# A change to a kernel

A Trainium2 kernel in Tile for eight cores. Each change is traced through the code before it is run; then its result is given, and at the end why.

## The inputs

From the reference program:

~~~python
D_MODEL = 1024
BATCH = 1
SEQ = 256
DEPTH = 2
HEAD_DIM = 64
ROPE_THETA = 10000.0
Q_BLOCK = 128
MLA_HEADS = 4
MLA_NOPE = 64
MLA_ROPE = 32
MLA_V = 64
MLA_Q_LORA = 256
MLA_KV_LORA = 128
MOBA_HEADS = 6
MOBA_BLOCK = 256
MOBA_TOPK = 3
MOBA_Q_CHUNK = 32
DIL_HEADS = 6
DIL_PAIRS = ((128, 1), (512, 4), (2048, 16))
MLA_W = MLA_HEADS * MLA_V
MOBA_W = MOBA_HEADS * HEAD_DIM
DIL_W = DIL_HEADS * HEAD_DIM
MIX_W = MLA_W + MOBA_W + DIL_W
SPLITS = (MLA_Q_LORA, MLA_KV_LORA, MLA_ROPE, 3 * MOBA_W, 3 * DIL_W)
N_IN = sum(SPLITS)
N_EXPERTS = 64
N_GROUPS = 8
EXP_PER_GROUP = N_EXPERTS // N_GROUPS
TOP_K = 2
D_EXPERT = 256
MOE_BLOCK = 128
ALPHA = (2 * DEPTH) ** 0.25
BETA = (8 * DEPTH) ** -0.25
LN_EPS = 1e-5
RMS_EPS = 1e-6
kernel_name = "hymba_mla_moba_dilated_grouped_moe"
_drawn_inputs = setup_float32
def setup_float32(seed: int = 0) -> dict:
    key = jax.random.key(0)
    ks = jax.random.split(key, 17)
    def nrm(k, shape, scale):
        return jax.random.normal(k, shape, jnp.float32) * scale
    x = nrm(ks[0], (BATCH, SEQ, D_MODEL), 1.0)
    col = jnp.concatenate([
        jnp.ones((MLA_Q_LORA + MLA_KV_LORA + MLA_ROPE + 2 * MOBA_W,), jnp.float32),
        jnp.full((MOBA_W,), BETA, jnp.float32),
        jnp.ones((2 * DIL_W,), jnp.float32),
        jnp.full((DIL_W,), BETA, jnp.float32)])
    w_in = nrm(ks[1], (DEPTH, D_MODEL, N_IN), D_MODEL ** -0.5) * col
    mla_q_norm = 1.0 + nrm(ks[2], (DEPTH, MLA_Q_LORA), 0.02)
    mla_w_uq = nrm(ks[3], (DEPTH, MLA_Q_LORA, MLA_HEADS * (MLA_NOPE + MLA_ROPE)), MLA_Q_LORA ** -0.5)
    mla_kv_norm = 1.0 + nrm(ks[4], (DEPTH, MLA_KV_LORA), 0.02)
    kv_col = jnp.tile(jnp.concatenate([jnp.ones((MLA_NOPE,), jnp.float32), jnp.full((MLA_V,), BETA, jnp.float32)]), MLA_HEADS)
    mla_w_ukv = nrm(ks[5], (DEPTH, MLA_KV_LORA, MLA_HEADS * (MLA_NOPE + MLA_V)), MLA_KV_LORA ** -0.5) * kv_col
    w_out = nrm(ks[6], (DEPTH, MIX_W, D_MODEL), MIX_W ** -0.5 * BETA)
    ln1_g = 1.0 + nrm(ks[7], (DEPTH, D_MODEL), 0.02)
    ln1_b = nrm(ks[8], (DEPTH, D_MODEL), 0.02)
    router_w = nrm(ks[9], (D_MODEL, N_EXPERTS), D_MODEL ** -0.5)
    router_b = nrm(ks[10], (N_EXPERTS,), 0.01)
    moe_w1 = nrm(ks[11], (DEPTH, N_EXPERTS, D_MODEL, D_EXPERT), D_MODEL ** -0.5)
    moe_w3 = nrm(ks[12], (DEPTH, N_EXPERTS, D_MODEL, D_EXPERT), D_MODEL ** -0.5)
    moe_w2 = nrm(ks[13], (DEPTH, N_EXPERTS, D_EXPERT, D_MODEL), D_EXPERT ** -0.5 * BETA)
    ln2_g = 1.0 + nrm(ks[14], (DEPTH, D_MODEL), 0.02)
    ln2_b = nrm(ks[15], (DEPTH, D_MODEL), 0.02)
    return {"x": x, "w_in": w_in, "mla_q_norm": mla_q_norm, "mla_w_uq": mla_w_uq,
            "mla_kv_norm": mla_kv_norm, "mla_w_ukv": mla_w_ukv, "w_out": w_out,
            "ln1_g": ln1_g, "ln1_b": ln1_b, "router_w": router_w, "router_b": router_b,
            "moe_w1": moe_w1, "moe_w3": moe_w3, "moe_w2": moe_w2,
            "ln2_g": ln2_g, "ln2_b": ln2_b}
def setup_float32(seed=0):
    import zlib
    import numpy as np
    out = dict(_drawn_inputs(seed))
    spreads = {}
    factors = {'mla_q_norm': 8.0, 'mla_kv_norm': 8.0}
    for name, (base, spread) in spreads.items():
        noise = np.random.default_rng([zlib.crc32(name.encode()), seed]).standard_normal(out[name].shape)
        drawn = base * np.exp(spread * noise) if base else spread * noise
        out[name] = __import__('jax').numpy.asarray(drawn.astype(out[name].dtype))
    for name, factor in factors.items():
        out[name] = (out[name] * factor).astype(out[name].dtype)
    return out
def setup_inputs():
    return {k: jnp.asarray(v).astype(jnp.bfloat16) for k, v in setup_float32(0).items()}
~~~

## The kernel

This version passes the check below. Parts that the changes do not touch are left out, as marked.

~~~python
import math
import ml_dtypes
import numpy as np
import concourse.bass as bass
import concourse.tile as tile
from concourse import mybir
BF = mybir.dt.bfloat16
F16 = mybir.dt.float16
F32 = mybir.dt.float32
U32 = mybir.dt.uint32
AF = mybir.ActivationFunctionType
OP = mybir.AluOpType
AX = mybir.AxisListType
ALPHA = 4 ** 0.25
NEG = -1e30
SLOTS = 64
WBUFS = 8
def input_shard_spec():
    c = ("core_a", "core_b", "hbm")
    return {
        "w_out": (None, c, None),
        "moe_w1": (None, c, None, None),
        "moe_w3": (None, c, None, None),
        "moe_w2": (None, c, None, None),
# ... lines 25 to 31 left out
    h = n // 2
    for j in range(h):
        m[j + h, j] = -1.0
        m[j, j + h] = 1.0
    return m
def _tables():
    eye = np.eye(128, dtype=np.float32)
    q = np.arange(256)[:, None]
    k = np.arange(256)[None, :]
    d = q - k
    causal = np.where(d >= 0, 0.0, NEG)
    cnt = ((d >= 0) & (d <= 128)).astype(int) + ((d >= 0) & (d % 4 == 0)) + ((d >= 0) & (d % 16 == 0))
    dil = np.where(cnt > 0, np.log(np.maximum(cnt, 1)) * 8.0, NEG)
    rot = np.zeros((128, 128), np.float32)
    rot[0:64, 0:64] = _rotm(64)
    rot[64:, 64:] = _rotm(64)
    per, sc = [], []
    for core in range(8):
        mla = core < 2
        bi = np.zeros((128, 128), np.float32) if mla else eye
        uk3 = np.zeros((128, 128), np.float32)
        if mla:
            for h in range(2):
                for i in range(32):
                    uk3[i, 64 * h + (i if i < 16 else i + 16)] = 1.0
        mk = causal if core < 5 else dil
        mask = np.concatenate([mk[0:128, 0:128], mk[128:256, 0:256]], axis=1).astype(np.float32)
        mhi = mask.astype(ml_dtypes.bfloat16).astype(np.float32)
        per.append(np.concatenate([bi, bi @ rot, uk3, uk3 @ rot, mhi, mask - mhi], axis=1))
        cs = np.zeros((2, 128, 256), np.float32)
        if mla:
            c, s = _rope(256, 32)
            for h in range(2):
                for half in range(2):
                    lo = 64 * h + 32 * half
                    cs[0, lo : lo + 16] = c.T
                    cs[1, lo : lo + 16] = s.T
        else:
            c, s = _rope(256, 64)
            cs[0] = np.concatenate([c.T] * 4)
            cs[1] = np.concatenate([s.T] * 4)
        a = np.zeros((128, 516), np.float32)
        a[:, 0] = 1.0 if mla else 0.0
        a[:, 1] = -0.5 if mla else 0.0
        a[:, 2] = 96 ** -0.5 if mla else 0.125
        a[:, 4:260] = cs[0]
        a[:, 260:516] = cs[1]
        sc.append(a)
    per = np.stack(per).astype(ml_dtypes.bfloat16)
    sc = np.stack(sc)
    triu = np.triu(np.ones((128, 128), np.float32), 1)
    sel = np.zeros((128, 2, 32), np.float32)
    selq = np.zeros((128, 128), np.float32)
    bones = np.zeros((128, 128), np.float32)
    for p in range(128):
        sel[p, 0, p % 16] = 1.0
        sel[p, 1, 16 + p % 16] = 1.0
        selq[(p // 16) % 4, p] = 1.0
        for r in range(128):
            if p // 64 == r // 64 and p % 16 == r % 16:
                bones[p, r] = 1.0 / 1024
    iota = np.tile(np.arange(64, dtype=np.float32), (128, 2))
    com = np.concatenate([eye, triu, selq, bones, iota, sel.reshape(128, 64)], axis=1).astype(ml_dtypes.bfloat16)
    return per, sc, com
def kernel(tc, ins, outs):
    nc = tc.nc
    out = outs[0]
    V, S, G, PE, SY = nc.vector, nc.scalar, nc.gpsimd, nc.tensor, nc.sync
    S.preload_act_table_set("natural_log_exp_and_others")
    per_np, sc_np, com_np = _tables()
    per_d = nc.inline_tensor(per_np)
    sc_d = nc.inline_tensor(sc_np)
    com_d = nc.inline_tensor(com_np)
    pid = SY.partition_id()
    nm = (pid + 6) // 8
    base = nm * 160 + nm * pid * 128 + 768 * ((pid + 3) // 8)
    stride_x = nm * 256
    with (
        tc.sbuf_pool(name="const", bufs=1) as cp,
        tc.sbuf_pool(name="work", bufs=1) as wp,
# ... lines 112 to 139 stand in the diff
        triu = com[:, 128:256]
        selq = com[:, 256:384]
        bonesb = com[:, 384:512]
        iota = com[:, 512:640]
# ... lines 144 to 213 stand in the diff
        oQ = [cp.tile([128, 1], F32 if l == 0 else BF, name=f"oQ{l}") for l in range(2)]
        for l in range(2):
            V.memset(oK[l][:], 1.0 / 128)
            V.memset(oQ[l][:], 1.0 / 256)
        pw = psum([128, 256])
        for _ in range(12):
            PE.matmul(pw[:], warm[:, 0:128], warm[:], start=True, stop=True)
        recvA = [[cp.tile([128, 1024], F32 if l == 0 else F16, name=f"recvA{l}{t}") for t in range(2)] for l in range(2)]
        recvB = cp.tile([128, 2, 1024], F16, name="recvB")
        recvG = [cp.tile([128, 2, 9], F16, name=f"recvG{l}") for l in range(2)]
        xT = cp.tile([128, 2048], F16, name="xT")
        xk = xT[:].rearrange("p (R k t a) -> p k t R a", R=8, k=8, t=2)
        xw = xT[:].rearrange("p (R k t a) -> p t k R a", R=8, k=8, t=2)
        for t in range(2):
            pt = psum([128, 8, 128], BF)
            for k in range(8):
                PE.transpose(pt[:, k], x_t[t][:, 128 * k : 128 * k + 128], ident)
# ... lines 231 to 236 stand in the diff
        identf = cp.tile([128, 128], F32, name="identf")
        G.tensor_copy(identf[:], ident)
        identf = identf[:]
        bonesf = cp.tile([128, 128], F32, name="bonesf")
        G.tensor_copy(bonesf[:], bonesb)
        bones = bonesf[:]
# ... lines 243 to 273 stand in the diff
            u["Nk"] = UNk[:].rearrange("p h i -> p (h i)")
            u["V"] = UV[:].rearrange("p h i -> p (h i)")
            us.append(u)
        lng = cp.tile([128, 8, 256], BF, name="lng")
# ... lines 278 to 287 stand in the diff
            PE.matmul(pt[:], ones[0:1, 0:32], rbr[:], start=True, stop=True)
            V.tensor_copy(rbf[:], pt[:])
            G.tensor_scalar(iota2[:], iota, -10000.0, None, OP.add)
        def flat(t):
            return t[:].rearrange("p t d -> p (t d)")
        nx = [0]
        def exchange(dst_t, dst, src_t, src, **kw):
            i = nx[0]
            nx[0] += 1
            rs, ls = tc.alloc_semaphore(f"xr{i}"), tc.alloc_semaphore(f"xl{i}")
            with tc.tile_critical(name=f"x{i}", done={(rs, 16): [dst_t], (ls, 16): [src_t]}):
                G.remote_dma_broadcast_einops(dst, src, remote_sem=rs, local_sem=ls, **kw)
        def layer_norm(recv, res, gi, l):
            hi = recv[0].dtype == F32
            sl = self32 if hi else sel
            pz = psum([128, 256])
            for j in range(4):
                for s in range(2):
                    qq = 2 * (j % 2) + s
# ... lines 307 to 323 stand in the diff
            xb = wp.tile([128, 256], BF if last else F16, name="xb", tag=f"xb{last}", bufs=2)
            xo = wp.tile([128, 256], F32, name="xo", tag="xo", bufs=2)
            outs_ = (xb,) if last else ((xo, xb) if gi == 0 else (xb, xo))
            for o in outs_:
                V.scalar_tensor_tensor(o[:], z[:], rs[:, 1:2], lng[:, 4 * gi + 2 + l], OP.mult, OP.add)
            return xo, xb
# ... lines 330 to 337 stand in the diff
                n = 32 if j == 3 else 128
# ... lines 339 to 344 stand in the diff
                Bh[j] = wp.tile([n, 256], F16, name=f"Bh{j}")
                if hi:
                    Bl[j] = wp.tile([n, 256], F16, name=f"Bl{j}")
                g = gg[0:n, j : j + 1]
                if j == 2:
                    pk = psum([128, 256])
                    PE.matmul(pk[:], oK[l][:], sq[2][:], start=True, stop=True)
                    SK = wp.tile([128, 256], F32, name="SK")
                    S.activation(SK[:], pk[:], AF.Ln, bias=eps[:, 0:1])
                    S.activation(SK[:], SK[:], AF.Exp, scale=expn)
                    if hi:
                        t2 = wp.tile([128, 256], F32, name="t2")
                        V.scalar_tensor_tensor(t2[:], pb[:], g, SK[:], OP.mult, OP.mult)
                        S.copy(Bh[2][:], t2[:])
                        V.tensor_tensor(Bl[2][:], t2[:], Bh[2][:], OP.subtract)
                    else:
                        V.scalar_tensor_tensor(Bh[2][:], pb[:], g, SK[:], OP.mult, OP.mult)
                elif hi:
                    S.activation(Bh[j][:], pb[:], AF.Copy, scale=g)
                    V.scalar_tensor_tensor(Bl[j][:], pb[:], g, Bh[j][:], OP.mult, OP.subtract)
                else:
                    V.tensor_scalar(Bh[j][:], pb[:], g, None, OP.mult)
            halves = (Bh, Bl) if hi else (Bh,)
            def acc(dst, terms):
                n = len(terms) * len(halves)
                i = 0
                for b in halves:
                    for lhs, j in terms:
                        PE.matmul(dst, lhs[0:32] if j == 3 else lhs, b[j][:], start=i == 0, stop=i == n - 1)
                        i += 1
            def rope(pr, nme):
                a = wp.tile([128, 512], F32, name="ra", tag="ra", bufs=2)
                c = wp.tile([128, 256], DT, name="rR", tag=f"{nme}R")
                V.tensor_tensor(a[:], pr[:].rearrange("p a b -> p (a b)"), cs, OP.mult)
                V.tensor_tensor(c[:], a[:, 0:256], a[:, 256:512], OP.add)
                return c
            pq = psum([128, 2, 256])
            acc(pq[:, 0], [(u["R"][0], 0), (u["R"][1], 1)])
            acc(pq[:, 1], [(u["Rr"][0], 0), (u["Rr"][1], 1)])
            qR = rope(pq, "q")
            pkk = psum([128, 2, 256])
            acc(pkk[:, 0], [(bI, 1), (uk3, 3)])
            acc(pkk[:, 1], [(bR, 1), (uk3r, 3)])
            kR = rope(pkk, "k")
            pn = psum([128, 2, 256])
            acc(pn[:, 0], [(u["N"][0], 0), (u["N"][1], 1)])
# ... lines 391 to 396 stand in the diff
                PE.matmul(pss[:, t : t + 1], sq[0][:, ts], oQ[l][:], start=True, stop=False)
                PE.matmul(pss[:, t : t + 1], sq[1][:, ts], oQ[l][:], start=False, stop=True)
            scq = wp.tile([128, 2], F32, name="scq")
# ... lines 400 to 471 stand in the diff
                PE.transpose(pt[:, c], x1[:, 128 * c : 128 * c + 128], identf)
            xr = wp.tile([128, 2, 4, 32], F32, name="xr")
            for c in range(2):
                o = xr[:, c].rearrange("p q (t a) -> p t q a", t=2)
                i = pt[:, c].rearrange("p (t q a) -> p t q a", t=2, q=4)
                if c:
                    V.tensor_copy(o, i)
                else:
                    S.copy(o, i)
            pl = psum([32, 64])
# ... lines 482 to 488 stand in the diff
            V.tensor_tensor(sb[:], s[:], rbf[:], OP.add)
            mx = wp.tile([32, 8, 8], F32, name="mx")
            for g in range(8):
                V.max(mx[:, g], sb[:, 8 * g : 8 * g + 8])
            gs = wp.tile([32, 8], F32, name="gs")
            V.tensor_tensor(gs[:], mx[:, :, 0], mx[:, :, 1], OP.add)
            gm = wp.tile([32, 4], F32, name="gm")
            V.tensor_reduce(gm[:, 0:1], gs[:], AX.X, OP.max)
            oh = wp.tile([32, 8], F32, name="ohg")
            V.tensor_scalar(oh[:], gs[:], gm[:, 0:1], None, OP.is_equal)
            t8 = wp.tile([32, 8], F32, name="t8")
            V.scalar_tensor_tensor(t8[:], oh[:], 1.0, mx[:, :, 1], OP.mult, OP.mult, accum_out=gm[:, 1:2])
            mk = wp.tile([32, 8, 8], F32, name="mk")
            V.scalar_tensor_tensor(mk[:].rearrange("p g e -> p (g e)"), sb[:], gm[:, 1:2], s[:], OP.is_ge, OP.mult)
            V.scalar_tensor_tensor(mk[:], mk[:], 1.0, oh[:].unsqueeze(2).broadcast_to([32, 8, 8]), OP.mult, OP.mult, accum_out=gm[:, 2:3])
            V.reciprocal(gm[:, 3:4], gm[:, 2:3])
            gt = wp.tile([32, 8, 9], F16, name="gt")
            V.tensor_copy(gt[:, :, 8], oh[:])
            V.tensor_scalar(gt[:, :, 0:8], mk[:], gm[:, 3:4], None, OP.mult)
            exchange(recvG[l], flat(recvG[l]), gt, gt[:].rearrange("p g e -> p (g e)"), rearrange="R (t a) (S e) -> S (R a) (t e)", sizes=dict(t=2, a=16, e=9))
        def moe(l):
            rg = recvG[l]
            m = rg[:, :, 8]
            pp1 = psum([128, 2])
            PE.matmul(pp1[:], triu, m, start=True, stop=True)
# ... lines 514 to 520 stand in the diff
                V.tensor_scalar(oh[:, t], iota2[:], pos[:, t : t + 1], None, OP.is_equal)
            px = psum([128, 8, SLOTS])
            for k in range(8):
                for t in range(2):
                    PE.matmul(px[:, k], recvB[:, t, 128 * k : 128 * k + 128], oh[:, t, 0:SLOTS], start=t == 0, stop=t == 1)
            xg = wp.tile([128, 8, SLOTS], F16, name="xg", tag="t2")
            S.copy(xg[:, 0:4], px[:, 0:4])
            V.tensor_copy(xg[:, 4:8], px[:, 4:8])
            y = big()
            def w13(pr):
                pa = psum([128, 2, 2, SLOTS])
                pb = psum([128, 2, 2, SLOTS])
                for which, pt in ((0, pa), (1, pb)):
                    for e2 in range(2):
                        wt = experts[l, 2 * pr + e2][which]
                        for mm in range(2):
                            for k in range(8):
                                PE.matmul(pt[:, e2, mm], wt[:, k, 128 * mm : 128 * mm + 128], xg[:, k], start=k == 0, stop=k == 7)
                sg = wp.tile([128, 2, 2, SLOTS], F32, name="sg", tag="sg", bufs=2)
                S.activation(sg[:], pa[:], AF.Exp, scale=-1.0)
                S.activation(sg[:], sg[:], AF.Ln, bias=eps[:, 2:3])
                S.activation(sg[:], sg[:], AF.Exp, scale=-1.0)
                return pa, pb, sg
            def act(pr, st):
                pa, pb, sg = st
                vb = wp.tile([128, 2, 2, SLOTS], F16, name="vb", tag="vb", bufs=2)
                V.tensor_tensor(vb[:], pb[:], Gt[:, 2 * pr : 2 * pr + 2].unsqueeze(2).broadcast_to([128, 2, 2, SLOTS]), OP.mult)
                ua = wp.tile([128, 2, 2, SLOTS], F16, name="ua", tag="ua", bufs=2)
                V.tensor_tensor(ua[:], sg[:], pa[:], OP.mult)
                hT = wp.tile([128, 2, 2, SLOTS], F16, name="hT", tag="hT", bufs=2)
                V.tensor_tensor(hT[:], ua[:], vb[:], OP.mult)
                return hT
            def w2(pr, hT):
                for hf in range(2):
                    for mm in range(2):
                        for e2 in range(2):
                            PE.matmul(
                                y[64 * e2 : 64 * e2 + 64, hf], hT[:, e2, mm], experts[l, 2 * pr + e2][2][:, mm, 512 * hf : 512 * hf + 512],
                                start=pr == 0 and mm == 0, stop=pr == 3 and mm == 1,
                            )
            st = w13(0)
            pG = psum([128, 8, SLOTS])
            for e in range(8):
                for t in range(2):
                    PE.matmul(pG[:, e], rg[:, t, e : e + 1].broadcast_to([128, 128]), oh[:, t, 0:SLOTS], start=t == 0, stop=t == 1)
            Gt = wp.tile([128, 8, SLOTS], F16, name="Gt", tag="SK")
            V.tensor_copy(Gt[:], pG[:])
            poh = psum([128, 2, 128], F16)
            for t in range(2):
                PE.transpose(poh[:, t], oh[:, t], ident16)
# ... lines 571 to 580 stand in the diff
            for t in range(2):
                part = wp.tile([128, 2048], F16, name="part", tag=f"part{t}")
                for hf in range(2):
                    pm = psum([128, 512])
                    PE.matmul(pm[:], ohT[:, t], yb[:, hf], start=True, stop=True)
                    if hf:
                        V.tensor_copy(part[:, 512:1024], pm[:])
                    else:
                        S.copy(part[:, 0:512], pm[:])
                exchange(recvA[1][t], recvA[1][t][:], part, part[:, 0:1024], rearrange="R (S a) f -> S (R a) f")
# ... lines 591 to 599 stand in the diff
                pt = psum([128, 2, 128], F16)
                for c in range(2):
                    PE.transpose(pt[:, c], x2b[:, 128 * c : 128 * c + 128], ident16)
                snd = wp.tile([128, 4, 2, 2, 16], F16, name="snd")
                for c in range(2):
                    o, i = snd[:, :, c].rearrange("p q t a -> p t q a"), pt[:, c].rearrange("p (t q a) -> p t q a", t=2, q=4)
                    if c:
                        S.copy(o, i)
# ... lines 608 to 613 stand in the diff
                exchange(recvO, recvO[:, 0:2048], x2b, x2b[:], repeat="R (g a) c -> S (R a) (g c)", sizes=dict(g=8, a=16))
                for t in range(2):
                    (SY if t else S).dma_start(out=out[0, 128 * t : 128 * t + 128, :], in_=recvO[:, 1024 * t : 1024 * t + 1024])
~~~

## The check

Each version is built for the chip and then run in the instruction-level simulator with its race detector on. The run must end, and the outputs must be finite and agree with the reference within bounds. A version can fail by a data race, a semaphore race, a deadlock, NaN or inf, wrong values, a read of memory that it has not written, or a refusal by the build. The simulator fills memory that was never written with NaN and refuses most reads of bytes that still belong to an earlier tile. Tile gives a tile its slot at its first write; tiles of one tag take their slots in the order in which the code first writes them, while other ready work may be reordered; a deadlock over slots is found when the kernel is built. The race detector takes semaphore waits and drains, with what follows from them, as order. Queue order serves between TensorE's matmuls and transposes, except in the row-tile case below; on another engine it does not order a compute instruction's write after an earlier compute instruction's read, whatever the distance. It also counts as data races, when nothing orders them, two engines on one PSUM bank and 32-partition quadrant, reads included; two matmuls from different row tiles of one tiling mode into one bank and quadrant; and two Pool instructions in which different Q7 cores both read or both write the same 16 partitions, the cores being counted from each operand's start partition. A wait on an engine's compute instruction covers its earlier compute instructions. Most reads of SBUF or PSUM bytes last written under another tensor's name are refused, padding included.

## Change 1, to the kernel above

~~~diff
--- before.py
+++ after.py
@@ -112,28 +112,44 @@
         tc.sbuf_pool(name="wexp", bufs=WBUFS) as wx,
         tc.psum_pool(name="ps", bufs=6) as pp,
         tc.psum_pool(name="psy", bufs=1) as py,
+        tc.manual_schedule(),
     ):
         def psum(shape, dt=F32):
             return pp.tile(shape, dt, name="ps", tag="ps")
         def big():
             return py.tile([128, 2, 512], F32, name="big", tag="big")
         w1s = [None, None]
-        def load_win(l, eng):
-            w = wp.tile([128, 8, 416], BF, name="w1in", tag="w1in")
+        def win_job(l, w, j, eng):
             src = ins["w_in"][l].rearrange("(k p) n -> p k n", p=128)
-            for j in (2, 0, 1):
-                eng.dma_start(out=w[:, :, 128 * j : 128 * j + 128], in_=src[:, :, bass.ds(base + 128 * j + stride_x * j, 128)])
-            eng.dma_start(out=w[:, :, 384:416], in_=src[:, :, 384:416])
-            w1s[l] = w
+            if j == 3:
+                return eng.dma_start(out=w[:, :, 384:416], in_=src[:, :, 384:416])
+            return eng.dma_start(out=w[:, :, 128 * j : 128 * j + 128], in_=src[:, :, bass.ds(base + 128 * j + stride_x * j, 128)])
         com = cp.tile([128, 704], BF, name="com")
         S.dma_start(out=com[:, 0:128], in_=com_d[:, 0:128])
         x_t = [wp.tile([128, 2048], BF, name="x_t", tag=f"part{t}") for t in range(2)]
         for t in range(2):
             S.dma_start(out=x_t[t][:, 0:1024], in_=ins["x"][0, 128 * t : 128 * t + 128, :])
-        load_win(0, SY)
-        S.dma_start(out=com[:, 128:704], in_=com_d[:, 128:704])
-        sc4 = cp.tile([128, 516], F32, name="sc4")
-        SY.dma_start(out=sc4[:], in_=sc_d[bass.ds(pid, 1)].rearrange("o p c -> (o p) c"))
+        w1s[0] = wp.tile([128, 8, 416], BF, name="w1in", tag="w1in")
+        win_job(0, w1s[0], 2, SY)
+        scl = cp.tile([128, 4], F32, name="scl")
+        SY.dma_start(out=scl[:], in_=sc_d[bass.ds(pid, 1), :, 0:4].rearrange("o p c -> (o p) c"))
+        gnr = wp.tile([6, 128], BF, name="gnr")
+        SY.dma_start(out=gnr[0:4], in_=ins["mla_q_norm"].rearrange("l (kt p) -> (l kt) p", p=128))
+        SY.dma_start(out=gnr[4:6], in_=ins["mla_kv_norm"][:, :])
+        win_job(0, w1s[0], 0, SY)
+        hp = pid % 2
+        raws = []
+        def load_u(l):
+            wuq = wp.tile([128, 2, 192], BF, name="wuq", tag=f"wuq{l}")
+            SY.dma_start(out=wuq[:], in_=ins["mla_w_uq"][l].rearrange("(kt p) n -> p kt n", p=128)[:, :, bass.ds(hp * 192, 192)])
+            wukv = wp.tile([128, 256], BF, name="wukv", tag=f"wukv{l}")
+            SY.dma_start(out=wukv[:], in_=ins["mla_w_ukv"][l][:, bass.ds(hp * 256, 256)])
+            raws.append((wuq, wukv))
+        load_u(0)
+        win_job(0, w1s[0], 1, SY)
+        win_job(0, w1s[0], 3, SY)
+        sc4 = cp.tile([128, 512], F32, name="sc4")
+        SY.dma_start(out=sc4[:], in_=sc_d[bass.ds(pid, 1), :, 4:516].rearrange("o p c -> (o p) c"))
         per = cp.tile([128, 1280], BF, name="per")
         SY.dma_start(out=per[:], in_=per_d[bass.ds(pid, 1)].rearrange("o p c -> (o p) c"))
         ident = com[:, 0:128]
@@ -144,70 +160,80 @@
         sel = com[:, 640:704].rearrange("p (s c) -> p s c", s=2)
         bI, bR, uk3, uk3r = (per[:, 128 * i : 128 * i + 128] for i in range(4))
         masks = [per[:, 512:896], per[:, 896:1280]]
-        alpha_c, expn, scale_c = sc4[:, 0:1], sc4[:, 1:2], sc4[:, 2:3]
-        cs = sc4[:, 4:516]
-        hp = pid % 2
-        raws = []
-        for l in range(2):
-            wuq = wp.tile([128, 2, 192], BF, name="wuq", tag=f"wuq{l}")
-            SY.dma_start(out=wuq[:], in_=ins["mla_w_uq"][l].rearrange("(kt p) n -> p kt n", p=128)[:, :, bass.ds(hp * 192, 192)])
-            wukv = wp.tile([128, 256], BF, name="wukv", tag=f"wukv{l}")
-            SY.dma_start(out=wukv[:], in_=ins["mla_w_ukv"][l][:, bass.ds(hp * 256, 256)])
-            gn = wp.tile([128, 3], BF, name=f"gn{l}")
-            S.dma_start(out=gn[:, 0:2], in_=ins["mla_q_norm"][l].rearrange("(kt p) -> p kt", p=128))
-            S.dma_start(out=gn[:, 2:3], in_=ins["mla_kv_norm"][l].rearrange("(p o) -> p o", o=1))
-            raws.append((wuq, wukv, gn))
+        alpha_c, expn, scale_c = scl[:, 0:1], scl[:, 1:2], scl[:, 2:3]
+        cs = sc4[:]
         wos = []
-        def load_wo(l):
+        def wo_job(l):
             w = wp.tile([128, 1024], BF, name="wo", tag="wo", bufs=2)
-            SY.dma_start(out=w[:], in_=ins["w_out"][l])
             wos.append(w)
-        load_wo(0)
+            return SY.dma_start(out=w[:], in_=ins["w_out"][l])
         xres0 = cp.tile([128, 256], BF, name="xres0")
-        xv = ins["x"][0].rearrange("(t R a) (q c) -> R t q a c", t=2, R=8, q=4)
-        for t in range(2):
-            for qq in range(4):
-                lo = 64 * t + 16 * qq
-                SY.dma_start(out=xres0[lo : lo + 16, :], in_=xv[bass.ds(pid, 1), t, qq].rearrange("o a c -> (o a) c"))
-        lnp = [wp.tile([4, 2, 2, 256], BF, name="lnp", tag=n) for n in ("P", "PT")]
-        for i, n in enumerate(("ln1_g", "ln1_b", "ln2_g", "ln2_b")):
-            S.dma_start(out=lnp[i // 2][:, i % 2], in_=ins[n].rearrange("l (q c) -> q l c", q=4))
+        lnp = wp.tile([4, 4, 2, 256], BF, name="lnp")
         rwb = wp.tile([128, 8, 64], BF, name="rwb")
-        S.dma_start(out=rwb[:], in_=ins["router_w"].rearrange("(k p) e -> p k e", p=128))
         rbr = wp.tile([1, 64], BF, name="rbr")
-        S.dma_start(out=rbr[:], in_=ins["router_b"].rearrange("(o e) -> o e", o=1))
+        def late_loads():
+            xv = ins["x"][0].rearrange("(t R a) (q c) -> R t q a c", t=2, R=8, q=4)
+            for t in range(2):
+                for qq in range(4):
+                    lo = 64 * t + 16 * qq
+                    SY.dma_start(out=xres0[lo : lo + 16, :], in_=xv[bass.ds(pid, 1), t, qq].rearrange("o a c -> (o a) c"))
+            for i, n in enumerate(("ln1_g", "ln1_b", "ln2_g", "ln2_b")):
+                SY.dma_start(out=lnp[:, i], in_=ins[n].rearrange("l (q c) -> q l c", q=4))
+            SY.dma_start(out=rwb[:], in_=ins["router_w"].rearrange("(k p) e -> p k e", p=128))
+            SY.dma_start(out=rbr[:], in_=ins["router_b"].rearrange("(o e) -> o e", o=1))
+            load_u(1)
         wdmas = []
         experts = {}
-        def throttled(ins_):
-            if len(wdmas) >= 3:
-                tc.add_manual_dep(
-                    ins_.ins, wdmas[-3].ins.name,
-                    mybir.DependencyInfo(mybir.DependencyClass.Sync, mybir.DependencyReason.DATA), reason="throttle",
-                )
-            wdmas.append(ins_)
-        def load_expert(l, e):
-            w = wx.tile([128, 6144], BF, name="wexp", tag="wexp")
-            w1 = w[:, 0:2048].rearrange("p (k f) -> p k f", k=8)
-            w3 = w[:, 2048:4096].rearrange("p (k f) -> p k f", k=8)
-            w2 = w[:, 4096:6144].rearrange("p (m f) -> p m f", m=2)
-            throttled(SY.dma_start(out=w1, in_=ins["moe_w1"][l, e].rearrange("(k p) f -> p k f", p=128)))
-            throttled(SY.dma_start(out=w3, in_=ins["moe_w3"][l, e].rearrange("(k p) f -> p k f", p=128)))
-            throttled(SY.dma_start(out=w2, in_=ins["moe_w2"][l, e].rearrange("(m p) f -> p m f", p=128)))
-            experts[l, e] = (w1, w3, w2)
-        for e in range(6):
-            load_expert(0, e)
-        load_win(1, SY)
-        load_wo(1)
-        for e in range(6, 8):
-            load_expert(0, e)
+        jobs = []
+        def expert_jobs(l, e):
+            def j0():
+                w = wx.tile([128, 6144], BF, name="wexp", tag="wexp")
+                w1 = w[:, 0:2048].rearrange("p (k f) -> p k f", k=8)
+                w3 = w[:, 2048:4096].rearrange("p (k f) -> p k f", k=8)
+                w2 = w[:, 4096:6144].rearrange("p (m f) -> p m f", m=2)
+                experts[l, e] = (w1, w3, w2)
+                return SY.dma_start(out=w1, in_=ins["moe_w1"][l, e].rearrange("(k p) f -> p k f", p=128))
+            jobs.append(j0)
+            jobs.append(lambda: SY.dma_start(out=experts[l, e][1], in_=ins["moe_w3"][l, e].rearrange("(k p) f -> p k f", p=128)))
+            jobs.append(lambda: SY.dma_start(out=experts[l, e][2], in_=ins["moe_w2"][l, e].rearrange("(m p) f -> p m f", p=128)))
         for e in range(8):
-            load_expert(1, e)
+            expert_jobs(0, e)
+        def win1():
+            w1s[1] = wp.tile([128, 8, 416], BF, name="w1in", tag="w1in")
+            return win_job(1, w1s[1], 2, SY)
+        jobs.append(win1)
+        for j in (0, 1, 3):
+            jobs.append(lambda j=j: win_job(1, w1s[1], j, SY))
+        jobs.append(lambda: wo_job(1))
+        for e in range(8):
+            expert_jobs(1, e)
+        def dep(a, b):
+            tc.add_manual_dep(
+                a.ins, b.ins.name,
+                mybir.DependencyInfo(mybir.DependencyClass.Sync, mybir.DependencyReason.DATA), reason="order",
+            )
+        def feed(n, after=None):
+            for _ in range(min(n, len(jobs))):
+                d = jobs.pop(0)()
+                if after is not None:
+                    dep(d, after)
+                    after = None
+                if len(wdmas) >= 3:
+                    dep(d, wdmas[-3])
+                wdmas.append(d)
+        wo_job(0)
+        feed(3)
+        late_loads()
+        feed(6)
         eps = cp.tile([128, 4], F32, name="eps")
         V.memset(eps[:, 0:1], 1e-6)
         V.memset(eps[:, 1:2], 1e-5)
         V.memset(eps[:, 2:3], 1.0)
         warm = cp.tile([128, 256], BF, name="warm")
         V.memset(warm[:], 0.0)
+        URs = [wp.tile([128, 4, 2, 32], BF, name=f"UR{l}") for l in range(2)]
+        for l in range(2):
+            G.memset(URs[l][:], 0.0)
         ones = cp.tile([128, 128], BF, name="ones")
         V.memset(ones[:], 1.0)
         oK = [cp.tile([128, 128], F32 if l == 0 else BF, name=f"oK{l}") for l in range(2)]
@@ -231,6 +257,7 @@
             pv = pt[:].rearrange("p k (R a) -> p k R a", a=16)
             V.tensor_copy(xw[:, t, 0:4], pv[:, 0:4])
             S.copy(xw[:, t, 4:8], pv[:, 4:8])
+        S.dma_start(out=com[:, 128:704], in_=com_d[:, 128:704])
         ident16 = cp.tile([128, 128], F16, name="ident16")
         G.tensor_copy(ident16[:], ident)
         ident16 = ident16[:]
@@ -243,31 +270,32 @@
         self32 = cp.tile([128, 2, 32], F32, name="self32")
         G.tensor_copy(self32[:], sel)
         us = []
-        for l in range(2):
-            wuq, wukv, gn = raws[l]
-            E = V if l == 0 else G
+        gnT = cp.tile([128, 6], F32, name="gnT")
+        def build_u(l, E):
+            wuq, wukv = raws[l]
             gg = wp.tile([128, 4], F32, name=f"gg{l}")
             E.memset(gg[:, 3:4], 1.0)
-            V.tensor_scalar(gg[:, 0:3], gn[:], -1.0, alpha_c, OP.add, OP.mult)
-            V.tensor_scalar(gg[:, 0:3], gg[:, 0:3], 1.0, None, OP.add)
+            E.tensor_scalar(gg[:, 0:2], gnT[:, 2 * l : 2 * l + 2], -1.0, alpha_c, OP.add, OP.mult)
+            E.tensor_scalar(gg[:, 2:3], gnT[:, 4 + l : 5 + l], -1.0, alpha_c, OP.add, OP.mult)
+            E.tensor_scalar(gg[:, 0:3], gg[:, 0:3], 1.0, None, OP.add)
             wv = wuq[:].rearrange("p kt (h j) -> p (kt h) j", h=2)
             wk = wukv[:].rearrange("p (h j) -> p h j", h=2)
             bIv = bI.rearrange("p (h j) -> p h j", h=2)
             u = {"g": gg}
-            UR = wp.tile([128, 4, 2, 32], BF, name=f"UR{l}")
+            UR = URs[l]
             URr = wp.tile([128, 4, 2, 32], BF, name=f"URr{l}")
             UN = wp.tile([128, 4, 64], BF, name=f"UN{l}")
             UNk = wp.tile([128, 2, 64], BF, name=f"UNk{l}")
             UV = wp.tile([128, 2, 64], BF, name=f"UV{l}")
-            G.memset(UR[:], 0.0)
-            V.tensor_scalar(UR[:, :, :, 0:16], wv[:, :, 64:96].rearrange("p g (s i) -> p g s i", s=2), alpha_c, None, OP.mult)
+            E.tensor_scalar(UR[:, :, :, 0:16], wv[:, :, 64:96].rearrange("p g (s i) -> p g s i", s=2), alpha_c, None, OP.mult)
+            E.tensor_scalar(UN[:], wv[:, :, 0:64], alpha_c, None, OP.mult)
+            E.tensor_scalar(UNk[:], wk[:, :, 0:64], alpha_c, None, OP.mult)
             UR0 = UR[:, 0:2].rearrange("p h s i -> p (h s i)")
-            V.tensor_tensor(UR0, UR0, bI, OP.add)
+            E.tensor_tensor(UR0, UR0, bI, OP.add)
             E.tensor_scalar(URr[:, :, 0], UR[:, :, 1], -1.0, None, OP.mult)
             E.tensor_copy(URr[:, :, 1], UR[:, :, 0])
-            V.tensor_scalar(UN[:], wv[:, :, 0:64], alpha_c, None, OP.mult)
-            V.tensor_scalar(UNk[:], wk[:, :, 0:64], alpha_c, None, OP.mult)
-            V.scalar_tensor_tensor(UV[:], wk[:, :, 64:128], alpha_c, bIv, OP.mult, OP.add)
+            E.tensor_scalar(UV[:], wk[:, :, 64:128], alpha_c, None, OP.mult)
+            E.tensor_tensor(UV[:], UV[:], bIv, OP.add)
             for n, tl in (("R", UR), ("Rr", URr)):
                 u[n] = [tl[:, 2 * kt : 2 * kt + 2].rearrange("p h s i -> p (h s i)") for kt in range(2)]
             u["N"] = [UN[:, 2 * kt : 2 * kt + 2].rearrange("p h i -> p (h i)") for kt in range(2)]
@@ -278,10 +306,11 @@
         rwf = cp.tile([128, 8, 64], F32, name="rwf")
         rbf = cp.tile([32, 64], F32, name="rbf")
         iota2 = cp.tile([128, 128], F32, name="iota2")
+        zev = {}
         def late_tables():
             for i in range(4):
                 pt = psum([128, 2, 256])
-                PE.matmul(pt[:], selq[0:4, :], lnp[i // 2][:, i % 2], start=True, stop=True)
+                PE.matmul(pt[:], selq[0:4, :], lnp[:, i], start=True, stop=True)
                 S.copy(lng[:, 2 * i : 2 * i + 2], pt[:])
             G.tensor_copy(rwf[:], rwb[:])
             pt = psum([32, 64])
@@ -307,17 +336,16 @@
                     PE.matmul(pz[32 * j : 32 * j + 32, :], sl[:, s], recv[j // 2][:, 256 * qq : 256 * qq + 256], start=s == 0, stop=s == 1)
             z = wp.tile([128, 256], F32, name="z", tag="sq0")
             st = wp.tile([128, 2], F32, name="st")
-            V.scalar_tensor_tensor(z[:], res[:], ALPHA, pz[:], OP.mult, OP.add, accum_out=st[:, 0:1])
+            zev[gi, l] = V.scalar_tensor_tensor(z[:], res[:], ALPHA, pz[:], OP.mult, OP.add, accum_out=st[:, 0:1])
             zz = wp.tile([128, 256], BF, name="zz")
             S.activation(zz[:], z[:], AF.Square, accum_out=st[:, 1:2])
             pm = psum([128, 2])
             PE.matmul(pm[:], bones, st[:], start=True, stop=True)
             mv = wp.tile([128, 4], F32, name="mv")
             V.tensor_copy(mv[:, 0:2], pm[:])
-            V.tensor_scalar(mv[:, 2:3], mv[:, 0:1], mv[:, 0:1], -1.0, OP.mult, OP.mult)
-            V.tensor_scalar(mv[:, 3:4], mv[:, 2:3], 1e-5, None, OP.add)
+            V.tensor_scalar(mv[:, 2:3], mv[:, 0:1], mv[:, 0:1], -1e-5, OP.mult, OP.add)
             rs = wp.tile([128, 2], F32, name="rs")
-            S.activation(rs[:, 0:1], mv[:, 1:2], AF.Ln, bias=mv[:, 3:4])
+            S.activation(rs[:, 0:1], mv[:, 2:3], AF.Ln, bias=mv[:, 1:2], scale=-1.0)
             S.activation(rs[:, 1:2], rs[:, 0:1], AF.Exp, scale=-0.5)
             V.scalar_tensor_tensor(z[:], z[:], mv[:, 0:1], lng[:, 4 * gi + l], OP.subtract, OP.mult)
             last = gi == 1 and l == 1
@@ -330,8 +358,10 @@
         def mixer(l):
             hi = l == 0
             DT = F32 if hi else F16
-            w, u, wo = w1s[l], us[l], wos[l]
-            gg = u["g"]
+            w, wo = w1s[l], wos[l]
+            if l:
+                u = us[l]
+                gg = u["g"]
             SQ = F32 if hi else BF
             Bh, Bl, sq = {}, {}, {}
             for j in (2, 0, 1, 3):
@@ -339,6 +369,15 @@
                 pb = psum([n, 256])
                 for k in range(8):
                     PE.matmul(pb[:], w[:, k, 128 * j : 128 * j + n], xk[:, k], start=k == 0, stop=k == 7)
+                if l and j == 2:
+                    feed(8, S.activation(wp.tile([128, 4], F32, name="dm")[:], pb[:, 0:4], AF.Square))
+                if hi and j == 2:
+                    pg = psum([128, 6], BF)
+                    PE.transpose(pg[:], gnr[:], ident[0:6, 0:6])
+                    V.tensor_copy(gnT[:], pg[:])
+                    build_u(0, V)
+                    u = us[0]
+                    gg = u["g"]
                 if j < 3:
                     sq[j] = wp.tile([128, 256], SQ, name="sq", tag=f"sq{j}")
                     S.activation(sq[j][:], pb[:], AF.Square)
@@ -391,6 +430,12 @@
             acc(pn[:, 1], [(u["Nk"], 2)])
             nN = wp.tile([128, 2, 256], DT, name="nN", tag="nN")
             S.copy(nN[:], pn[:])
+            pv = psum([128, 2, 128])
+            for t in range(2):
+                for i, b in enumerate(halves):
+                    PE.matmul(pv[:, t], b[2][:, 128 * t : 128 * t + 128], u["V"], start=i == 0, stop=i == len(halves) - 1)
+            vt = wp.tile([128, 2, 128], DT, name="vt", tag="vt")
+            S.copy(vt[:], pv[:])
             pss = psum([128, 2])
             for t in range(2):
                 ts = slice(128 * t, 128 * t + 128)
@@ -400,72 +445,80 @@
             S.activation(scq[:], pss[:], AF.Ln, bias=eps[:, 0:1])
             S.activation(scq[:], scq[:], AF.Exp, scale=expn)
             V.tensor_scalar(scq[:], scq[:], scale_c, None, OP.mult)
-            if l == 0:
-                late_tables()
-            pS = big()
+            pS1 = big()
+            pS0 = [psum([128, 128]) for _ in range(2)]
+            pSs = {(t, h): (pS1[:, h, 0:256] if t else pS0[h][:]) for t in range(2) for h in range(2)}
             off = (0, 128)
-            for t in range(2):
-                nk = 128 * (t + 1)
+            for t in (1, 0):
                 for h in range(2):
                     for i in range(2):
-                        PE.matmul(pS[:, h, off[t] : off[t] + nk], ident, masks[i][:, off[t] : off[t] + nk], start=i == 0, stop=False)
+                        PE.matmul(pSs[t, h], ident, masks[i][:, off[t] : off[t] + 128 * (t + 1)], start=i == 0, stop=False)
+            for t in (1, 0):
+                nk = 128 * (t + 1)
                 for qq, kk, i in ((nN[:, 0], nN[:, 1], 0), (qR, kR, 1)):
                     for h in range(2):
                         hs = slice(64 * h, 64 * h + 64)
-                        PE.matmul(pS[:, h, off[t] : off[t] + nk], qq[hs, 128 * t : 128 * t + 128], kk[hs, 0:nk], start=False, stop=i == 1)
-            pv = psum([128, 2, 128])
-            for t in range(2):
-                for i, b in enumerate(halves):
-                    PE.matmul(pv[:, t], b[2][:, 128 * t : 128 * t + 128], u["V"], start=i == 0, stop=i == len(halves) - 1)
-            vt = wp.tile([128, 2, 128], DT, name="vt", tag="vt")
+                        PE.matmul(pSs[t, h], qq[hs, 128 * t : 128 * t + 128], kk[hs, 0:nk], start=False, stop=i == 1)
             nmx = wp.tile([128, 2, 2], F32, name="nmx")
             lsum = wp.tile([128, 2, 2], F32, name="lsum")
             rl = wp.tile([128, 2, 2], F32, name="rl")
-            P = wp.tile([128, 2, 384], DT, name="P", tag="P")
-            for t in range(2):
+            P = {}
+            for t in (1, 0):
                 nk = 128 * (t + 1)
-                V.tensor_reduce(nmx[:, t], pS[:, :, off[t] : off[t] + nk], AX.X, OP.max, negate=True)
+                if t:
+                    V.tensor_reduce(nmx[:, 1], pS1[:, :, 0:256], AX.X, OP.max, negate=True)
+                else:
+                    for h in range(2):
+                        V.tensor_reduce(nmx[:, 0, h : h + 1], pS0[h][:], AX.X, OP.max, negate=True)
                 V.tensor_scalar(nmx[:, t], nmx[:, t], scq[:, t : t + 1], None, OP.mult)
                 for h in range(2):
-                    S.activation(P[:, h, off[t] : off[t] + nk], pS[:, h, off[t] : off[t] + nk], AF.Exp, bias=nmx[:, t, h : h + 1], scale=scq[:, t : t + 1], accum_out=lsum[:, t, h : h + 1])
-            V.tensor_copy(vt[:], pv[:])
+                    P[t, h] = wp.tile([128, nk], DT, name="P", tag=f"P{t}{h}")
+                    S.activation(P[t, h][:], pSs[t, h], AF.Exp, bias=nmx[:, t, h : h + 1], scale=scq[:, t : t + 1], accum_out=lsum[:, t, h : h + 1])
             idt = identf if hi else ident16
-            PT = wp.tile([128, 3, 2, 128], DT, name="PT", tag="PT")
-            os_ = {}
-            parts = []
-            for t in range(2):
-                nb = t + 1
-                b0 = t
+            PT, po, pO, oT = {}, {}, {}, {}
+            def trans(t):
+                for h in range(2):
+                    pT = psum([128, t + 1, 128], DT)
+                    for i in range(t + 1):
+                        PE.transpose(pT[:, i], P[t, h][:, 128 * i : 128 * i + 128], idt)
+                    PT[t, h] = wp.tile([128, t + 1, 128], DT, name="PT", tag=f"PT{t}{h}")
+                    (S.copy if h and not t else V.tensor_copy)(PT[t, h][:], pT[:])
+            def pvmul(t):
+                po[t] = psum([128, 2, 64])
+                for h in range(2):
+                    for i in range(t + 1):
+                        PE.matmul(po[t][:, h], PT[t, h][:, i], vt[:, i, 64 * h : 64 * h + 64], start=i == 0, stop=i == t)
                 V.reciprocal(rl[:, t], lsum[:, t])
-                pT = [psum([128, 2, 128], DT) for _ in range(nb)]
-                for i in range(nb):
-                    for h in range(2):
-                        PE.transpose(pT[i][:, h], P[:, h, 128 * (b0 + i) : 128 * (b0 + i) + 128], idt)
-                    (S.copy if i else V.tensor_copy)(PT[:, b0 + i], pT[i][:])
-                po = psum([128, 2, 64])
-                for h in range(2):
-                    for i in range(nb):
-                        PE.matmul(po[:, h], PT[:, b0 + i, h], vt[:, i, 64 * h : 64 * h + 64], start=i == 0, stop=i == nb - 1)
                 oS = wp.tile([128, 2, 64], DT, name="oS", tag="oS", bufs=2)
-                V.tensor_tensor(oS[:], po[:], rl[:, t].unsqueeze(2).broadcast_to([128, 2, 64]), OP.mult)
+                V.tensor_tensor(oS[:], po[t][:], rl[:, t].unsqueeze(2).broadcast_to([128, 2, 64]), OP.mult)
+                po[t] = oS
+            def otr(t):
                 pO = psum([128, 128], DT)
-                PE.transpose(pO[:], oS[:].rearrange("p h d -> p (h d)"), idt)
-                oT = wp.tile([128, 2, 128], F16, name="oT", tag="oT", bufs=2)
-                S.copy(oT[:, 0], pO[:])
-                ng = 1
+                PE.transpose(pO[:], po[t][:].rearrange("p h d -> p (h d)"), idt)
+                oT[t] = wp.tile([128, 2, 128], F16, name="oT", tag="oT", bufs=2)
+                S.copy(oT[t][:, 0], pO[:])
                 if hi:
-                    V.tensor_tensor(oT[:, 1], pO[:], oT[:, 0], OP.subtract)
-                    ng = 2
+                    V.tensor_tensor(oT[t][:, 1], pO[:], oT[t][:, 0], OP.subtract)
+            def outp(t):
+                ng = 2 if hi else 1
                 part = wp.tile([128, 1024 if hi else 2048], DT, name="part", tag=f"part{t}")
                 for hf in range(2):
                     pm = psum([128, 512])
                     for i in range(ng):
-                        PE.matmul(pm[:], oT[:, i], wo[:, 512 * hf : 512 * hf + 512], start=i == 0, stop=i == ng - 1)
+                        PE.matmul(pm[:], oT[t][:, i], wo[:, 512 * hf : 512 * hf + 512], start=i == 0, stop=i == ng - 1)
                     if hf:
                         V.tensor_copy(part[:, 512:1024], pm[:])
                     else:
                         S.copy(part[:, 0:512], pm[:])
                 exchange(recvA[l][t], recvA[l][t][:], part, part[:, 0:1024], rearrange="R (S a) f -> S (R a) f")
+            trans(1)
+            pvmul(1)
+            trans(0)
+            otr(1)
+            pvmul(0)
+            outp(1)
+            otr(0)
+            outp(0)
         def router(l, x1):
             pt = psum([128, 2, 128])
             for c in range(2):
@@ -482,7 +535,7 @@
             for i in range(8):
                 PE.matmul(pl[:], xr[:, i % 2, i // 2], rwf[:, i], start=i == 0, stop=i == 7)
             s = wp.tile([32, 64], F32, name="s")
-            S.activation(s[:], pl[:], AF.Exp, scale=-1.0)
+            zev["r", l] = S.activation(s[:], pl[:], AF.Exp, scale=-1.0)
             V.tensor_scalar(s[:], s[:], 1.0, None, OP.add)
             V.reciprocal(s[:], s[:])
             sb = wp.tile([32, 64], F32, name="sbr")
@@ -514,7 +567,8 @@
             pp2 = psum([128, 2])
             PE.matmul(pp2[:], ones[:], m, start=True, stop=True)
             pos = wp.tile([128, 2], F32, name="pos")
-            V.scalar_tensor_tensor(pos[:], m, -10000.0, pp1[:], OP.mult, OP.add)
+            zev["p", l] = V.scalar_tensor_tensor(pos[:], m, -10000.0, pp1[:], OP.mult, OP.add)
+            feed((11, 9)[l], zev["p", l])
             V.tensor_tensor(pos[:, 1:2], pos[:, 1:2], pp2[:, 0:1], OP.add)
             oh = wp.tile([128, 2, 128], F16, name="oh")
             for t in range(2):
@@ -571,10 +625,12 @@
             ohT = wp.tile([128, 2, 128], F16, name="ohT")
             S.copy(ohT[:], poh[:])
             for pr in range(4):
+                nst = w13(pr + 1) if pr < 3 else None
                 h_ = act(pr, st)
-                if pr < 3:
-                    st = w13(pr + 1)
                 w2(pr, h_)
+                st = nst
+                if l == 0 and pr < 3:
+                    feed((2, 3, 0)[pr])
             yb = wp.tile([128, 2, 512], F16, name="yb", tag="ra", bufs=2)
             S.copy(yb[:, 0], y[:, 0])
             V.tensor_copy(yb[:, 1], y[:, 1])
@@ -591,9 +647,14 @@
         res = xres0
         for l in range(2):
             mixer(l)
+            if l == 0:
+                build_u(1, G)
+                late_tables()
             x1, x1b = layer_norm(recvA[l], res, 0, l)
             exchange(recvB, flat(recvB), x1b, x1b[:], repeat="R (g a) c -> S (R a) (g c)", sizes=dict(g=8, a=16))
+            feed(2, zev[0, l])
             router(l, x1)
+            feed(2, zev["r", l])
             moe(l)
             x2, x2b = layer_norm(recvA[1], x1, 1, l)
             if l == 0:
@@ -608,6 +669,7 @@
                     else:
                         V.tensor_copy(o, i)
                 exchange(xT, xT[:], snd, snd[:].rearrange("p q c t a -> p (q c t a)"), repeat="R f x -> S f (R x)")
+                feed(2, zev[1, 0])
                 res = x2
             else:
                 recvO = wp.tile([128, 3328], BF, name="recvO", tag="w1in")
~~~

### Trace

1. The diff, hunk by hunk.
   - Pools: `tc.manual_schedule()` is added. `load_win` becomes `win_job`, one DMA per column block of `w1in`. `sc4` is split into `scl` [128,4] and `sc4` [128,512]. `gnr` [6,128] replaces the `gn` tiles. `load_u(0)` is moved earlier.
   - Loads: `wo_job`, `late_loads`, `lnp` [4,4,2,256], a `jobs` list, and `feed(n, after)`, which issues jobs and adds dependencies. The `URs` memsets move to Pool.
   - The `com[:, 128:704]` load moves to after the transposes.
   - `build_u(l, E)` reads `gnT`. `late_tables` reads `lnp[:, i]`.
   - `layer_norm`: `zev` handles, and a variance through `scale=-1.0`.
   - `mixer`: a `dm` activation with `feed(8)`, a `pg` transpose, `pv`/`vt` earlier, scores in `pS1` (big) and `pS0` (two ps banks), P/PT tags per (t,h), and a reordered tail.
   - `router` and `moe`: `zev` handles, `feed((11, 9)[l])`, `w13(pr+1)` before `act(pr)`, and feeds in the pr loop.
   - Main loop: `build_u(1, G)`, `late_tables`, and feeds of 2.

2. `scl` and `sc4`. Host columns 0:4 go to `scl` and 4:516 to `sc4`, so `cs = sc4[:]` has 512 columns, matching `a` [128,512] in `rope`. Both are written under their own names before use. This closes.

3. `gnr` to `gnT`. Rows 0..3 are (l kt) and rows 4..5 are the kv norms. The transpose takes [6,128] with a 6x6 identity into `pg` [128,6] bf16: six elements, unit step, even count, so whole words. `V.tensor_copy` reads it. `build_u` takes columns 2l, 2l+1 and 4+l: 0,1,4 for l=0 and 2,3,5 for l=1. This is the old `gn` order.

4. Is everything in `build_u(1, G)` legal on Pool? The operands `gnT`, `scl`, `wuq`, `wukv`, `URs` and `per` are all in SBUF; the Trainium skill bars PSUM for GpSimd. Each instruction starts at partition 0 over 128 partitions, so each core meets only its own 16. `raws[1]` is appended in `late_loads`, traced before. The `URs` memsets are on Pool; for l=0 the reader is VectorE, a cross-engine dependency on a tile, which Tile orders.

5. `layer_norm`: `mv[:,2]` = mean² - 1e-5. Ln then takes -1·mv2 + mv1 = E[z²] - mean² + 1e-5, the same value as before. This closes arithmetically.

6. PSUM. There are six `ps` banks plus `big`, which takes two. In the mixer, `pb`, `pg` and `pk` are at most three live. The scores hold `pS0` as two banks until their Exp, which all come before `trans`. In `moe`, `w13(0)` holds two; `pG` and `poh` drain in turn. `w13(1)` then makes four live before `act(0)` releases two. That is at most four across the loop, below six. `pS1` gives 2 KiB per h, so the K=64 row tiles of h=0 and h=1 write different banks (`pS0` likewise has one bank each). The mask matmuls span K=128 and precede on the queue. No collision shows. `y` takes `big` after `pS1` is read by Exp; that holds in program order.

7. Could the SY queue hang under program order? For layer 1, `wexp` slots free after `w2` of layer 0. The first layer-1 expert job comes from `feed(2, zev[1, 0])`, after `moe(0)` was traced in full. `w1in` for layer 1 is first written in the pr loop of `moe(0)`, after `mixer(0)` used the old tile. `wo` has two buffers. Each `after` instruction is traced before its feed, and each throttle points to an earlier DMA. No cycle is found.

8. Does every job get issued before its reader? `expert_jobs` appends three entries. The list is 8·3 = 24 for layer 0; then `win1` plus j=0,1,3, which is 4; then `wo_job(1)`, 1; then 8·3 = 24. The total is 53, numbered 1..53. Job 51 is expert (1,7) w1 with its tile, 52 is w3, and 53 is w2.

9. Feeds in trace order.
   - `feed(3)` and `feed(6)`: 9.
   - Main loop l=0: `feed(2, zev[0, l])` 11, `feed(2, zev["r", l])` 13. `moe(0)` feeds 11: 24. All of layer 0's experts exist before `w13(0)`, so this layer closes exactly.
   - pr loop, l=0: (2,3,0) gives 29, exactly `win1`, three blocks and `wo_job(1)`. `mixer(1)` finds `w1s[1]` and `wos[1]`.
   - `feed(2, zev[1, 0])`: 31, which is (1,0) w1 and w3.
   - `mixer(1)`, j=2 only: `feed(8)`: 39.
   - l=1: 41, then 43.
   - `moe(1)`: `feed((11, 9)[1])` = 9: 52.
   - pr loop: guarded by `l == 0`, nothing. The `else` branch after `moe(1)` has no feed.

10. Is 52 of 53 a miscount? Layer 1's share is 2+8+2+2+9 = 23 against 24 needed. `feed` is a new name, so each call stands on an added line, and all of those are counted. Job 53, `jobs.append(lambda: SY.dma_start(out=experts[l, e][2], ...moe_w2...))` for (1,7), is never popped.

11. What reads that range? In `moe(1)`, pr=3, e2=1, `w2` reads `experts[l, 2 * pr + e2][2][:, mm, 512 * hf : ...]`, which is experts[1,7][2], elements 4096..6143 of the new `wexp` tile. No KeyError arises, since job 51 set the tuple. Job 51 wrote 0..2047 and job 52 wrote 2048..4095 of that tile; nothing wrote the last third under its name. The slot is one of eight, and its earlier holder was a layer-0 expert, so the bytes were last written under another tile. Four matmuls (hf 0..1, mm 0..1) read them. The check refuses such a read before any value could be compared.

12. Remaining places. `com[:, 128:704]` is loaded before `sel`, `bonesb` and `iota` are used in traced order; the transposes use only columns 0:128. `late_tables` runs before the first `layer_norm`, so `lng`, `rwf` and `rbf` are ready. The tail order `trans(1), pvmul(1), trans(0), otr(1), ...` reads each dictionary entry after it is set.

13. Weighing. No race, cycle or illegal operand was found in the new lines. The one fault is certain on every schedule: the last expert's w2 is never fetched in layer 1, so the matmul near the end reads bytes of its tile that no instruction wrote. The forecast is a refused read of unwritten or stale memory. Wrong values would be the alternative only if the read were let through.

Verdict before the run: it reads memory that it has not written, or goes out of bounds (chance of passing: 3 in 100).

### Result

The version read memory that it had not written, or went out of bounds.

~~~text
concourse.bass_interp.WorkerFailure: Worker process crashed during simulation: 1 (exit code 1), 2 (exit code 1), 3 (exit code 1), 4 (exit code 1), 5 (exit code 1), 6 (exit code 1), 7 (exit code 1), 8 (exit code 1)
Worker 1 raised RuntimeError: Attempt to read data for sbuf tensor wexp_1404 (id: 213) accessed memory that's potentially conflicting with
- wexp_633 (line 190, id: 121)
(The other workers' errors are in this exception's `raised`, and on stderr.)
~~~

## Trying a fix

Steps 9 to 11 found this: `wexp_1404` is the `wexp` tile of expert (1,7), its last third unwritten, and `wexp_633` the slot's layer-0 holder (line 190). A repair must pop job 53 before `w2` reads; `moe(1)`'s feed, where 51 and 52 go, needs 10.

~~~diff
--- before.py
+++ after.py
@@ -569,5 +569,5 @@
             pos = wp.tile([128, 2], F32, name="pos")
             zev["p", l] = V.scalar_tensor_tensor(pos[:], m, -10000.0, pp1[:], OP.mult, OP.add)
-            feed((11, 9)[l], zev["p", l])
+            feed((11, 10)[l], zev["p", l])
             V.tensor_tensor(pos[:, 1:2], pos[:, 1:2], pp2[:, 0:1], OP.add)
             oh = wp.tile([128, 2, 128], F16, name="oh")
~~~

The fed total becomes 43 + 10 = 53, the length of the list, so the last third of the (1,7) tile is written under its own name before `w2` is traced. The added DMA uses a slot already held by that tile and waits only for an earlier DMA, so it closes no cycle. The remaining risk is a race or wrong value that the refused read hid; steps 2 to 7 found none. Chance of passing: 90 in 100.

The patched version passed the check.

The run confirms that one more popped job ends the refused read, and that nothing hidden behind it fails the check; the patched version was not run on a chip. The patch cures the fault: the load of the last third is now issued, and no part of the change is given up. That `wexp_1404` is expert (1,7)'s tile follows from the count, since the message prints no expert number. By the count, the missing job could also be popped by raising an earlier layer-1 call by one, such as `feed(8)` in `mixer(1)`; that was not run.

## Why change 1 failed

The deciding rule is the check's refusal of bytes last written under another tensor's name. Before the change `load_expert` issued all three loads of each expert together, so no count could fall short. By the code a chip running the failing version would be harmed: the last expert of layer 1 on each core would multiply by a layer-0 expert's `w2` weights (not run).

The trace in hindsight. Steps 8 to 11 decided it, and they hold: the count of jobs, the count of pops, the missing load and its reader. One clause of step 1 is false, without bearing on the verdict: the `URs` memsets do not move to Pool, since the old line `G.memset(UR[:], 0.0)` was already there; they only move earlier. The first result settles that the version builds and that worker 1 stops at a refused read of a `wexp` tile; all eight workers crashed, but the other seven errors are not printed. The patched version, which differs in one number, settles that the other new lines meet the check. Step 12's order of loads and tables and step 7's absence of a cycle rested partly on reading the traced order, and the patched version shares both.

To carry over. When loads become a queue drained by numbered calls, sum the queue's entries and every call's count over the whole run, and check that each entry, the last included, is popped before its reader.
